# A change to a kernel

A Trainium2 kernel in Tile. Each change is traced through the code before it is run; then its result is given, and at the end why.

## The inputs

From the reference program:

~~~python
D_MODEL = 1024
BATCH = 1
SEQ = 256
DEPTH = 2
HEAD_DIM = 64
EPS = 1e-6
N_BRANCH = 3
CONV_WIDTH = D_MODEL
CONV_KERNEL = 31
RET_HEADS = 4
RET_QK_DIM = D_MODEL // RET_HEADS
RET_V_DIM = 2 * RET_QK_DIM
RET_CHUNK = 128
RET_THETA = 10000.0
ATTN_HEADS = D_MODEL // HEAD_DIM
ATTN_KV_HEADS = 4
ATTN_WINDOW = 128
ATTN_BLOCK = 128
ROPE_THETA = 500000.0
ROPE_DIM = HEAD_DIM // 4
IN_SPLITS = (
    2 * CONV_WIDTH,
    CONV_WIDTH,
    RET_HEADS * RET_QK_DIM,
    RET_HEADS * RET_QK_DIM,
    RET_HEADS * RET_V_DIM,
    RET_HEADS * RET_V_DIM,
    ATTN_HEADS * HEAD_DIM,
    ATTN_KV_HEADS * HEAD_DIM,
    ATTN_KV_HEADS * HEAD_DIM,
    ATTN_HEADS * HEAD_DIM,
    N_BRANCH * D_MODEL,
)
IN_WIDTH = sum(IN_SPLITS)
D_MIX = D_MODEL
N_Q_HEADS = 8
N_KV_HEADS = 2
GQA_GROUP = N_Q_HEADS // N_KV_HEADS
D_ATTN = N_Q_HEADS * HEAD_DIM
D_KV = N_KV_HEADS * HEAD_DIM
WINDOW = 128
ATT_BLOCK = 128
N_BUCKETS = 32
MAX_DISTANCE = 128
D_CONV = D_MIX // 4
CONV_WIDTH_2 = 3
def setup_inputs(seed=0):
    out = dict(first_inputs(seed))
    for name, value in second_inputs(seed + 1).items():
        if name != "x":
            out[name + "_2"] = value
    return out
def setup_inputs(seed=0):
    import zlib
    import numpy as np
    out = dict(_drawn_inputs(seed))
    spreads = {}
    factors = {'conv_b': 4.766,
     'conv_ln_g': 7.603,
     'conv_ln_b': 8.0,
     'q_norm_g': 8.0,
     'k_norm_g': 8.0,
     'attn_sink': 8.0,
     'norm1_g_2': 6.029,
     'norm2_g_2': 8.0,
     'q_norm_g_2': 8.0,
     'k_norm_g_2': 8.0,
     'attn_sink_2': 22.073,
     'sgu_b_2': 8.0,
     'out_norm_g_2': 6.944}
    for name, (base, spread) in spreads.items():
        noise = np.random.default_rng([zlib.crc32(name.encode()), seed]).standard_normal(out[name].shape)
        drawn = base * np.exp(spread * noise) if base else spread * noise
        out[name] = __import__('jax').numpy.asarray(drawn.astype(out[name].dtype))
    for name, factor in factors.items():
        out[name] = (out[name] * factor).astype(out[name].dtype)
    return out
~~~

## The kernel

This version passes the check below. Parts that the changes do not touch are left out, as marked.

~~~python
import math
from contextlib import ExitStack, nullcontext
import concourse.bass as bass
import concourse.tile as tile
from concourse import mybir
from concourse._compat import with_exitstack
F32 = mybir.dt.float32
F32R = mybir.dt.float32r
BF16 = mybir.dt.bfloat16
U32 = mybir.dt.uint32
I32 = mybir.dt.int32
AF = mybir.ActivationFunctionType
ALU = mybir.AluOpType
AX = mybir.AxisListType
PSUM = bass.MemoryType.PSUM
DRAM = bass.MemoryType.DRAM
P = 128
T = 256
D = 1024
KT = 8
DEPTH = 2
EPS = 1e-6
NEG = -1e30
RET_H = 4
LEAD = 420
MIX_ORDER = "0s12c3"
ORDER = False
PEER_NS, PEER_NI, ACT_T, AHEAD = 40, 12, 0, 2
UNORM = 2
HOLD, MARK = 2, 7
RAW_BUFS, HI_BUFS, LO_BUFS = 2, 3, 2
CONV_FIRST, CONV_STEP, TAPS, ADA_FIRST = 20, 4, 4, 38
W_IN_SLABS = (["ak", "av"] + [f"{n}{i}" for n in ("aq", "ag", "rq", "rk") for i in range(4)]
              + [f"{n}{i}" for n in ("cv", "rv", "rg") for i in range(8)]
              + [f"{n}{i}" for n in ("cg", "g0_", "g1_", "g2_") for i in range(4)])
@with_exitstack
def two_blocks_kernel(ctx: ExitStack, tc: tile.TileContext, ins: dict, out: bass.AP, stages=None):
    nc = tc.nc
    stages = stages or (("h", 0), ("h", 1), ("m", 0), ("p", 0), ("m", 1), ("p", 1))
    glob = ctx.enter_context(tc.tile_pool(name="glob", bufs=1))
    wpool = ctx.enter_context(tc.tile_pool(name="wpool", bufs=2))
    def const(name, shape, dt=F32, src=None, pool=glob):
        t = pool.tile(shape, dt, tag=name, name=name, bufs=1)
        nc.sync.dma_start(t, ins[name] if src is None else src)
        return t
    ident = const("ident", [P, P])
    ones_d = glob.tile([P, P], F32, tag="ones_d", name="ones_d")
    nc.vector.memset(ones_d, 1.0 / D)
    eps_c = glob.tile([P, 1], F32, tag="eps_c", name="eps_c")
    nc.vector.memset(eps_c, EPS)
    xT = glob.tile([P, KT, T], F32, tag="xT", name="xT")
    with tc.high_priority(offset=4 * LEAD):
        for k2 in range(KT // 2):
            nc.sync.dma_start(xT[:, 2 * k2:2 * k2 + 2, :], ins["xT"][:, 2 * k2:2 * k2 + 2, :])
    upool = ctx.enter_context(tc.tile_pool(name="upool", bufs=1))
    rinv = glob.tile([P, T], F32, tag="rinv", name="rinv")
    h_hi = glob.tile([P, KT, T], F32R, tag="h_hi", name="h_hi")
    h_lo = glob.tile([P, KT, T], F32R, tag="h_lo", name="h_lo")
    uid = [0]
    def nm(base):
        uid[0] += 1
        return f"{base}_{uid[0]}"
    def split(hi, lo, src):
        return nc.scalar.copy(hi, src), nc.vector.tensor_tensor(lo, src, hi.bitcast(F32), op=ALU.subtract)
    after = [None, None, 0, 0]
    def slab(src):
        with tc.high_priority(offset=LEAD):
            raw = wpool.tile([P, KT, 256], F32, tag="raw", name=nm("raw"), bufs=RAW_BUFS)
            nc.sync.dma_start(raw, src)
            hi = wpool.tile([P, KT, 256], F32R, tag="hi", name=nm("hi"), bufs=HI_BUFS)
            lo = wpool.tile([P, KT, 256], F32R, tag="lo", name=nm("lo"), bufs=LO_BUFS)
            with ExitStack() as es:
                after[2] += 1
                if after[0] is not None and HOLD < after[2] < HOLD + 5:
                    es.enter_context(tc.issue_after(after[0]))
                    es.enter_context(tc.issue_after(after[1]))
                nc.scalar.copy(hi, raw)
                nc.vector.tensor_tensor(lo, raw, hi.bitcast(F32), op=ALU.subtract)
        return hi, lo
    def mm_T(ps, w, act, k0=0, k1=KT):
        wh, wl = w
        ah, al = act
        for ct in range(2):
            c = slice(ct * P, (ct + 1) * P)
            for kt in range(k0, k1):
                s, e = kt == k0, kt == k1 - 1
                nc.tensor.matmul(ps[:, ct, :], wh[:, kt, c], ah[:, kt, :], start=s, stop=False)
                nc.tensor.matmul(ps[:, ct, :], wh[:, kt, c], al[:, kt, :], start=False, stop=False)
                m = nc.tensor.matmul(ps[:, ct, :], wl[:, kt, c], ah[:, kt, :], start=False, stop=e)
        return m
    def mm_R(ps, w, act):
        wh, wl = w
        ah, al = act
        for tt in range(2):
            c = slice(tt * P, (tt + 1) * P)
            for kt in range(KT):
                nc.tensor.matmul(ps[:, tt, :], ah[:, kt, c], wh[:, kt, :], start=kt == 0, stop=False)
                nc.tensor.matmul(ps[:, tt, :], ah[:, kt, c], wl[:, kt, :], start=False, stop=False)
                nc.tensor.matmul(ps[:, tt, :], al[:, kt, c], wh[:, kt, :], start=False, stop=kt == KT - 1)
    def u_tiles(dt=F32R):
        return [upool.tile([P, KT, T], dt, tag=t, name=nm(t)) for t in ("uh", "ul")]
    def rsqrt_wide(tmp, v, scale, r=None):
        t = tmp()
        r = tmp() if r is None else r
        nc.scalar.activation(t, v, AF.Sqrt, bias=eps_c, scale=scale)
        nc.vector.reciprocal(r, t)
        nc.vector.tensor_scalar(t, v, -0.5 * scale, -0.5 * EPS, op0=ALU.mult, op1=ALU.add)
        nc.vector.tensor_tensor(t, t, r, op=ALU.mult)
        nc.vector.tensor_tensor(t, t, r, op=ALU.mult)
        nc.vector.scalar_tensor_tensor(r, t, 1.5, r, op0=ALU.add, op1=ALU.mult)
        return r
    def rsqrt_small(pool, v, n, scale=1.0):
        ve, y, t = [pool.tile([P, 8], F32, tag=f"rs{i}", name=nm(f"rs{i}"))[:, :n] for i in range(3)]
        nc.vector.tensor_scalar(ve, v, scale, EPS, op0=ALU.mult, op1=ALU.add)
        nc.vector.tensor_scalar(y.bitcast(I32), ve.bitcast(I32), 1, None, op0=ALU.logical_shift_right)
        nc.vector.tensor_scalar(y.bitcast(I32), y.bitcast(I32), -1.0, float(0x5F3759DF), op0=ALU.mult, op1=ALU.add)
        for _ in range(3):
            nc.vector.scalar_tensor_tensor(t, ve, -0.5, y, op0=ALU.mult, op1=ALU.mult)
            nc.vector.tensor_tensor(t, t, y, op=ALU.mult)
            nc.vector.scalar_tensor_tensor(y, t, 1.5, y, op0=ALU.add, op1=ALU.mult)
        return y
    class Norm:
        def __init__(self, stage, ps, tmp, rt):
            self.ps, self.tmp, self.rt = ps, tmp, rt
            self.g, self.shift = gain(*stage)
            self.u = u_tiles()
        def acc(self, k2):
            with tc.high_priority(offset=LEAD + 100):
                self._acc(k2)
        def end(self):
            with tc.high_priority(offset=LEAD + 100):
                self._end()
            return self.u
        def _acc(self, k2):
            sq = self.tmp()
            nc.scalar.activation(sq, xT[:, 2 * k2:2 * k2 + 2, :], AF.Square)
            for k in range(2):
                nc.tensor.matmul(self.ps, ones_d, sq[:, k, :], start=(k2 == 0 and k == 0),
                                 stop=(k2 == KT // 2 - 1 and k == 1))
            for kt in (2 * k2, 2 * k2 + 1):
                g = self.g[:, kt:kt + 1]
                hi = self.u[0][:, kt, :]
                nc.scalar.activation(hi, xT[:, kt, :], AF.Copy, scale=g)
                nc.vector.scalar_tensor_tensor(self.u[1][:, kt, :], xT[:, kt, :], g, hi.bitcast(F32),
                                               op0=ALU.mult, op1=ALU.subtract)
        def _end(self):
            g, shift = self.g, self.shift
            r = rsqrt_wide(self.rt, self.ps, 1.0, rinv)
            for k2 in range(KT // 2):
                h = self.tmp()
                for k in range(2):
                    kt = 2 * k2 + k
                    nc.vector.scalar_tensor_tensor(h[:, k, :], xT[:, kt, :], g[:, kt:kt + 1], r,
                                                   op0=ALU.mult, op1=ALU.mult)
                    if shift is None:
                        a, d = split(h_hi[:, kt, :], h_lo[:, kt, :], h[:, k, :])
                    else:
                        sh = shift[:, kt:kt + 1]
                        a = nc.scalar.activation(h_hi[:, kt, :], h[:, k, :], AF.Identity, bias=sh)
                        d = nc.vector.scalar_tensor_tensor(h_lo[:, kt, :], h[:, k, :], sh, h_hi[:, kt, :].bitcast(F32),
                                                           op0=ALU.add, op1=ALU.subtract)
                    if kt == MARK:
                        after[:3] = [a.ins, d.ins, 0]
    def shift_bias(ps, pool, w, sh2):
        for ct in range(2):
            for kt in range(KT):
                for i in range(2):
                    nc.tensor.matmul(ps[:, ct, 0:2], w[i][:, kt, ct * P:(ct + 1) * P], sh2[:, kt, :],
                                     start=kt == 0 and i == 0, stop=kt == KT - 1 and i == 1)
        b = pool.tile([P, 2], F32, tag="sb", name=nm("sb"))
        nc.vector.tensor_reduce(b, ps[:, :, 0:2], axis=AX.X, op=ALU.add)
        return b
    rbc = rinv[:, None, :].to_broadcast([P, 2, T])
    def head_norm_R(pool, p, n, tag, nb, sqtag, sqb):
        qn = pool.tile([P, n, 64], F32, tag=tag, name=nm("qn"), bufs=nb)
        nc.scalar.copy(qn, p)
        sq = pool.tile([P, n, 64], F32, tag=sqtag, name=nm("hsq"), bufs=sqb)
        nc.scalar.activation(sq, qn, AF.Square)
        ss = pool.tile([P, 8], F32, tag="hss", name=nm("hss"))
        nc.vector.tensor_reduce(ss[:, :n], sq, axis=AX.X, op=ALU.add)
        r = rsqrt_small(pool, ss[:, :n], n, 1.0 / 64)
        nc.vector.tensor_tensor(qn, qn, r[:, :, None].to_broadcast([P, n, 64]), op=ALU.mult)
        return qn
    drp = ctx.enter_context(tc.tile_pool(name="drp", bufs=1, space=DRAM))
    h_layers = [l for k, l in stages if k == "h"]
    stages_m = [l for k, l in stages if k == "m"]
    if stages_m:
        tb_dram = [drp.tile([P, 383], F32, tag=f"tb{h}", name=f"tb{h}") for h in range(8)]
        g_dram = [drp.tile([13, P, T, 8], F32, tag=f"gd{i}", name=f"gd{i}") for i in range(DEPTH)]
    mods = {}
    if stages_m:
        for l in stages_m:
            mods[l] = glob.tile([P, 48], F32, tag=f"mod{l}", name=f"mod{l}")
            nc.sync.dma_start(mods[l], ins["b_ada"][l])
    gains = {}
    for k, l in stages:
        src = {"h": "norm_g", "m": "norm1_g", "p": "norm2_g"}[k]
        gains[k, l] = glob.tile([P, KT], F32, tag=f"gain{k}{l}", name=f"gain{k}{l}")
# ... lines 199 to 202 left out
    def gain(k, l):
        g = gains[k, l]
        if k == "h":
            return g, None
        while ada[l]:
            ada[l].pop(0)()
        o = 0 if k == "m" else 24
        nc.vector.scalar_tensor_tensor(g, mods[l][:, o + 8:o + 16], 1.0, g, op0=ALU.add, op1=ALU.mult)
        sh = mods[l][:, o:o + 8]
        sh2 = shifts[k, l] = glob.tile([P, KT, 2], F32R, tag=f"sh{k}{l}", name=f"sh{k}{l}")
        split(sh2[:, :, 0], sh2[:, :, 1], sh)
        return g, sh
    def ada_units(l, pool, cact):
        for j in range(48):
            def unit(j=j):
                w = pool.tile([P, D], F32, tag="S", name=nm("ada"), bufs=2)
                nc.sync.dma_start(w, ins["w_ada"][l, j])
                t = pool.tile([P, 1], F32, tag="adt", name=nm("adt"))
                nc.vector.scalar_tensor_tensor(w, w, 1.0, cact, op0=ALU.mult, op1=ALU.mult, accum_out=t)
                nc.vector.tensor_tensor(mods[l][:, j:j + 1], mods[l][:, j:j + 1], t, op=ALU.add)
            yield unit
    def toeplitz(pool, psum):
        relb = pool.tile([P, 1024], F32, tag="S", name="relb", bufs=2)[:32].rearrange("p (h c) -> p h c", h=8)
        ow = pool.tile([P, 1024], F32, tag="S", name="ow", bufs=2)
# ... lines 227 to 230 left out
        for h in range(8):
            pb = psum.tile([P, 512], F32, tag="sc", name=nm("ptb"), bufs=2)
            nc.tensor.matmul(pb[:, :383], relb[:, h, :], oneh, start=True, stop=True)
            row = pool.tile([P, 512], F32, tag="X", name=nm("row"), bufs=3)
            nc.vector.scalar_tensor_tensor(row[:, :383], pb[:, :383], 8.0, outw, op0=ALU.mult, op1=ALU.add)
            nc.scalar.dma_start(tb_dram[h], row[:, :383])
    def first_block(layers, following):
        with ExitStack() as bx:
            cp = bx.enter_context(tc.tile_pool(name="b1c", bufs=1))
            wk = bx.enter_context(tc.tile_pool(name="b1w", bufs=2))
            ps = bx.enter_context(tc.tile_pool(name="b1ps", bufs=2, space=PSUM))
# ... lines 242 to 244 left out
            if stages_m:
                cact = wk.tile([P, D], F32, tag="c_rows", name=nm("c_rows"), bufs=1)
# ... lines 247 to 250 left out
            norm = Norm(stages[0], ps.tile([P, 2, T], F32, tag="tr", name=nm("st"), bufs=2)[:, 0, :],
                        lambda: wk.tile([P, 2, T], F32, tag="X", name=nm("nx"), bufs=3),
                        lambda: wk.tile([P, T], F32, tag="w256", name=nm("rt"), bufs=2))
# ... lines 254 to 264 left out
    def hybrid(l, wk, psp, cst, uu, follow, toep, ada):
        def cc(name, shape):
            t = wk.tile(shape, F32, tag=name, name=nm(name), bufs=1)
            nc.sync.dma_start(t, ins[name][l])
            return t
        b_gate = cc("b_gate", [P, 24])
# ... lines 271 to 280 left out
        BUFS = {"A": 3, "Q": 4, "S": 2, "V": 1, "B": 2, "O": 3, "G": 2, "H": 2, "W": 1, "X": 3, "Y": 2}
        def tl(tag, shape=(P, 2, T)):
            return wk.tile(list(shape), F32, tag=tag, name=nm(tag), bufs=BUFS[tag])
        def bank(tag="mm"):
            return psp.tile([P, 2, T], F32, tag=tag, name=nm(tag), bufs={"mm": 3, "sc": 2, "tr": 2, "o": 1}[tag])
        lgam = wk.tile([P, 8], F32, tag="lgam", name=nm("lgam"), bufs=1)
# ... lines 287 to 289 left out
        for i, g in enumerate((qgr, kgr)):
            pair = []
            for n in ("rope_c", "rope_s"):
                t = wk.tile([P, 2, 16], F32, tag=f"{n}{i}", name=nm("rp"), bufs=1)
# ... lines 294 to 298 left out
        conv = wk.tile([P, KT, T], F32, tag="conv", name=nm("conv"), bufs=1)
        taps = []
        convs = list(range(KT))
        seen = [CONV_FIRST]
        def after_slab():
            for _ in range(2):
                if ada and nslab[0] > ADA_FIRST:
                    ada.pop(0)()
            for _ in range(TAPS):
                if taps:
                    taps.pop(0)()
            nslab[0] += 1
            if convs and nslab[0] >= seen[0]:
                seen[0] += CONV_STEP
                conv_unit(convs.pop(0))
        def z(name, orient="T", act=None):
            w = slab(ins["w_in"][l, W_IN_SLABS.index(name)])
            p = bank()
            (mm_T if orient == "T" else mm_R)(p, w, act or hh)
            return p
        def conv_unit(c, act=None):
# ... lines 320 to 324 left out
            sg = wk.tile([P, T], F32, tag="sg", name=nm("sg"))
            nc.scalar.activation(sg, p[:, 1, :], AF.Sigmoid)
            v = wk.tile([P, T + 30], F32, tag="cv", name=nm("cv"), bufs=2)
# ... lines 328 to 331 left out
            def tap(k):
                if k == 0:
                    nc.vector.tensor_scalar(a, v[:, :T], dw[:, c, 0:1], cb[:, c:c + 1], op0=ALU.mult, op1=ALU.add)
                else:
                    nc.vector.scalar_tensor_tensor(a, v[:, k:k + T], dw[:, c, k:k + 1], a, op0=ALU.mult, op1=ALU.add)
            taps.extend([lambda k=k: tap(k) for k in range(31)])
        def conv_norm():
# ... lines 339 to 354 left out
            r = rsqrt_wide(lambda: wk.tile([P, T], F32, tag="w256", name=nm("rt")), pv[:, 0, :], 1.0)
# ... lines 356 to 363 left out
        def operand():
            ops[0] += 1
            return [wk.tile([P, KT, T], F32R, tag=t, name=nm(t), bufs=1) for t in ("op_hi", "op_lo")] if ops[0] % 2 \
                else u_tiles()
        def silu_gate(name, tag="H"):
            p = z(name)
            g = tl(tag)
            nc.scalar.activation(g, p, AF.Silu)
            after_slab()
            return g
        merged = []
        def project(name, ops, b, first):
            for s in range(4):
                pg = z(f"g{b}_{s}")
                sg = tl("Y")
                for k in range(2):
                    col = b * 8 + 2 * s + k
                    nc.scalar.activation(sg[:, k, :], pg[:, k, :], AF.Sigmoid, bias=b_gate[:, col:col + 1])
                after_slab()
                p = bank()
                if len(ops) == 1:
                    mm_T(p, slab(ins[name][l, s]), ops[0])
                else:
                    for ct in range(2):
                        w = slab(ins[name][l, 2 * s + ct])
                        wh, wl = [x.rearrange("p k (h c) -> p (k h) c", h=2) for x in w]
                        for kt in range(2 * KT):
                            ah, al = [x[:, kt % KT, :] for x in ops[kt // KT]]
                            e = kt == 2 * KT - 1
                            nc.tensor.matmul(p[:, ct, :], wh[:, kt, :], ah, start=kt == 0, stop=False)
                            nc.tensor.matmul(p[:, ct, :], wh[:, kt, :], al, start=False, stop=False)
                            nc.tensor.matmul(p[:, ct, :], wl[:, kt, :], ah, start=False, stop=e)
                after_slab()
                if first:
                    merged.append(tl("Q"))
                m = merged[s]
                if first:
                    nc.vector.tensor_tensor(m, p, sg, op=ALU.mult)
                else:
                    nc.vector.tensor_tensor(sg, p, sg, op=ALU.mult)
                    nc.gpsimd.tensor_tensor(m, m, sg, op=ALU.add)
        def qk_R(name, rope, gcol, dst):
            p = z(name, "R")
            qn = head_norm_R(wk, p.rearrange("p a (h d) -> p (a h) d", h=4), 8, "Q", BUFS["Q"], "W", BUFS["W"])
            v = qn.rearrange("p (a h) d -> p a h d", a=2)
            c = wk.tile([P, 2, 4, 16], F32, tag="rc", name=nm("rc"))
            s = wk.tile([P, 2, 4, 16], F32, tag="rsn", name=nm("rsn"))
            nc.vector.tensor_tensor(c, v[:, :, :, 0:16], rope[0][:, :, None, :].to_broadcast([P, 2, 4, 16]), op=ALU.mult)
            nc.vector.tensor_tensor(s, v[:, :, :, 0:16], rope[1][:, :, None, :].to_broadcast([P, 2, 4, 16]), op=ALU.mult)
            nc.vector.tensor_tensor(v[:, :, :, 0:8], c[:, :, :, 0:8], s[:, :, :, 8:16], op=ALU.subtract)
            nc.vector.tensor_tensor(v[:, :, :, 8:16], c[:, :, :, 8:16], s[:, :, :, 0:8], op=ALU.add)
            pt = bank("tr")
            for k in range(2):
                for tt in range(2):
                    nc.tensor.transpose(pt[:, k, tt * P:(tt + 1) * P],
                                        qn[:, tt * 4 + 2 * k:tt * 4 + 2 * k + 2, :].rearrange("p a d -> p (a d)"), ident)
            nc.scalar.activation(dst, pt, AF.Copy, scale=gcol[:, 0:1])
            after_slab()
            return dst
        def attn_pair(s, k, qT, kT, va, gate):
            m = 2 * s + k
            kk = m // 4
            sc = tl("S", (P, 4, T))
            mx = wk.tile([P, 2, 2], F32, tag="mx", name=nm("mx"), bufs=3)
            for par in range(2):
                off = 64 * par
                pb = bank("sc")
                for it in range(2):
                    nc.tensor.matmul(pb[:, it, :], qT[off:off + 64, k, it * P:(it + 1) * P],
                                     kT[off:off + 64, kk, :], start=True, stop=True)
                for it in range(2):
                    nc.vector.tensor_tensor_reduce(sc[:, 2 * par + it, :], pb[:, it, :], cst["mask1"][:, it, :], 0.125,
                                                   sink[:, m, par:par + 1], ALU.add, ALU.max,
                                                   mx[:, par, it:it + 1])
            nc.vector.tensor_scalar(mx, mx, -1.0, None, op0=ALU.mult)
            es = wk.tile([P, 2, 2], F32, tag="es", name=nm("es"), bufs=3)
            nc.vector.tensor_tensor(es, mx, sink[:, m, :, None].to_broadcast([P, 2, 2]), op=ALU.add)
            sm = wk.tile([P, 2, 2], F32, tag="sm", name=nm("sm"), bufs=3)
            for par in range(2):
                for it in range(2):
                    q = 2 * par + it
                    nc.scalar.activation(sc[:, q, :], sc[:, q, :], AF.Exp, bias=mx[:, par, it:it + 1],
                                         accum_out=sm[:, par, it:it + 1])
            nc.scalar.activation(es, es, AF.Exp)
            nc.vector.tensor_tensor(sm, sm, es, op=ALU.add)
            nc.vector.reciprocal(sm, sm)
            po = bank("o")
            for par in range(2):
                off = 64 * par
                kv = 2 * kk + par
                for it in range(2):
                    q = 2 * par + it
                    nc.vector.tensor_scalar(sc[:, q, :], sc[:, q, :], sm[:, par, it:it + 1], None, op0=ALU.mult)
                pt = bank("tr")
                for jt in range(2):
                    for it in range(2):
                        nc.tensor.transpose(pt[:, jt, it * P:(it + 1) * P],
                                            sc[:, 2 * par + it, jt * P:(jt + 1) * P], ident)
                pT = tl("B")
                nc.scalar.copy(pT, pt)
                for jt in range(2):
                    nc.tensor.matmul(po[off:off + 64, 0, :], va[:, jt, kv * 64:(kv + 1) * 64], pT[:, jt, :],
                                     start=jt == 0, stop=jt == 1)
            nc.vector.tensor_tensor(gate[:, k, :], po[:, 0, :], gate[:, k, :], op=ALU.mult)
        for c in range(UNORM):
            conv_unit(convs.pop(0), uu)
            after_slab()
        kT = qk_R("ak", ropes[1], kgc, wk.tile([P, 2, T], F32, tag="kT", name=nm("kT"), bufs=1))
        pvv = z("av", "R")
        va = wk.tile([P, 2, T], F32, tag="va", name=nm("va"), bufs=1)
        nc.scalar.copy(va, pvv)
        after_slab()
        aop = operand()
        def attn_s(s):
            qT = qk_R(f"aq{s}", ropes[0], qgc, tl("Q"))
            gate = silu_gate(f"ag{s}", "G")
            for k in range(2):
                attn_pair(s, k, qT, kT, va, gate)
            split(aop[0][:, 2 * s:2 * s + 2, :], aop[1][:, 2 * s:2 * s + 2, :], gate)
        rops = [None, None]
        def ret_head(h):
            if h % 2 == 0:
                rops[h // 2] = operand()
            rot = []
            for s in range(2):
                p = z(("rq", "rk")[s] + str(h))
                tc_ = tl("X")
                ts_ = tl("X")
                nc.vector.tensor_tensor(tc_, p, cst["cos_r"][:, None, :].to_broadcast([P, 2, T]), op=ALU.mult)
                nc.vector.tensor_tensor(ts_, p, cst["sin_r"][:, None, :].to_broadcast([P, 2, T]), op=ALU.mult)
                o = tl("A")
                nc.gpsimd.tensor_tensor(o[:, 0, :], tc_[:, 0, :], ts_[:, 1, :], op=ALU.subtract)
                nc.gpsimd.tensor_tensor(o[:, 1, :], tc_[:, 1, :], ts_[:, 0, :], op=ALU.add)
                rot.append(o)
                after_slab()
            v = tl("V", (P, 2, 512))
            for s in range(2):
                p = z(f"rv{2 * h + s}", "R")
                nc.scalar.copy(v[:, :, s * T:(s + 1) * T], p)
                after_slab()
            dec = tl("X")
            db = tl("X")
            nc.scalar.activation(dec, cst["dist_f"], AF.Exp, scale=lgam[:, h:h + 1])
            nc.scalar.activation(db, cst["dist_b"], AF.Exp, scale=lgam[:, 4 + h:5 + h])
            nc.gpsimd.tensor_tensor(dec, dec, db, op=ALU.mult)
            sT = tl("O")
            pb = bank("sc")
            for jt in range(2):
                for k in range(2):
                    nc.tensor.matmul(pb[:, jt, :], rot[1][:, k, jt * P:(jt + 1) * P], rot[0][:, k, :],
                                     start=k == 0, stop=k == 1)
            nc.vector.scalar_tensor_tensor(sT, pb, 1.0 / 16, dec, op0=ALU.mult, op1=ALU.mult)
            gates = [silu_gate(f"rg{2 * h + i}") for i in range(2)]
            o_sb = []
            for it in range(2):
                po = bank("sc").rearrange("p a b -> p (a b)")
                for jt in range(2):
                    nc.tensor.matmul(po, sT[:, jt, it * P:(it + 1) * P], v[:, jt, :], start=jt == 0, stop=jt == 1)
                st = wk.tile([P, 6], F32, tag="bst", name=nm("bst"))
                nc.vector.bn_stats(st, po)
                mv = wk.tile([P, 2], F32, tag="bmv", name=nm("bmv"))
                nc.vector.bn_aggr(mv, st)
                r = rsqrt_small(wk, mv[:, 1:2], 1)
                nb = wk.tile([P, 1], F32, tag="nb", name=nm("nb"))
                nc.vector.scalar_tensor_tensor(nb, mv[:, 0:1], -1.0, r, op0=ALU.mult, op1=ALU.mult)
                o = tl("O", (P, 512))
                nc.scalar.activation(o, po, AF.Identity, bias=nb[:, 0:1], scale=r[:, 0:1])
                o_sb.append(o)
            op = rops[h // 2]
            for d2 in range(2):
                pt = bank("tr")
                for k in range(2):
                    for it in range(2):
                        dt_ = 2 * d2 + k
                        nc.tensor.transpose(pt[:, k, it * P:(it + 1) * P], o_sb[it][:, dt_ * P:(dt_ + 1) * P], ident)
                nc.vector.tensor_tensor(gates[d2], pt, gates[d2], op=ALU.mult)
                c0 = 4 * (h % 2) + 2 * d2
                split(op[0][:, c0:c0 + 2, :], op[1][:, c0:c0 + 2, :], gates[d2])
        attn_s(0)
        attn_s(1)
        ret_head(0)
        attn_s(2)
        attn_s(3)
        ret_head(1)
        project("w_attn_out", [aop], 2, True)
        ret_head(2)
        ret_head(3)
        conv_norm()
        project("w_ret_out", rops, 1, False)
        if toep:
            toeplitz(wk, psp)
        cop = operand()
        for s in range(4):
            g = silu_gate(f"cg{s}")
            nc.vector.tensor_tensor(g, g, conv[:, 2 * s:2 * s + 2, :], op=ALU.mult)
            split(cop[0][:, 2 * s:2 * s + 2, :], cop[1][:, 2 * s:2 * s + 2, :], g)
        project("w_conv_out", [cop], 0, False)
        mop = operand()
        for s in range(4):
            split(mop[0][:, 2 * s:2 * s + 2, :], mop[1][:, 2 * s:2 * s + 2, :], merged[s])
        norm = follow and Norm(follow, bank("tr")[:, 0, :], lambda: tl("X"),
                               lambda: wk.tile([P, T], F32, tag="w256", name=nm("rt")))
        for s in range(4):
            p = bank()
            mm_T(p, slab(ins["w_out"][l, s]), mop)
            xs = xT[:, 2 * s:2 * s + 2, :]
            nc.vector.tensor_tensor(xs, xs, p, op=ALU.add)
            if norm:
                norm.acc(s)
        return norm and norm.end()
    def mix(l, uu, follow):
        with ExitStack() as bx:
            wk = bx.enter_context(tc.tile_pool(name=f"mx{l}", bufs=2))
            psp = bx.enter_context(tc.tile_pool(name=f"mxp{l}", bufs=2, space=PSUM))
            mod = mods[l]
            def cc(name, shape, src=None):
                t = wk.tile(shape, F32, tag=name, name=nm(name), bufs=1)
                nc.scalar.dma_start(t, ins[name][l] if src is None else src)
                return t
            BUFS = {"A": 3, "S": 4, "B": 4, "X": 4, "Y": 6}
            def tl(tag, shape=(P, 2, T)):
                return wk.tile(list(shape), F32, tag=tag, name=nm(tag), bufs=BUFS[tag])
            def bank(tag="mm"):
                return psp.tile([P, 2, T], F32, tag=tag, name=nm(tag), bufs={"mm": 3, "sc": 2, "tr": 2, "o": 1}[tag])
            qg = cc("q_norm_g2", [P, 1])
            kg = cc("k_norm_g2", [P, 1])
            sink = cc("attn_sink2", [P, 8])
            convw = cc("conv_w", [P, 2, 3])
            sguw = cc("sgu_w", [P, 4, P])
            sgub = cc("sgu_b", [P, 2, P])
            ong = cc("out_norm_g", [P, KT])
            causal = cc("causal", [P, P], src=ins["causal"])
            toep = wk.tile([P, 8, T], F32, tag="toep", name=nm("toep"), bufs=1)
            for h in range(8):
                src = tb_dram[h]
                nc.scalar.dma_start(toep[:, h, :], bass.AP(tensor=src.tensor, offset=src.offset + 127,
                                                         ap=[[382, P], [1, T]]))
            hh = (h_hi, h_lo)
            nslab = [0]
            def z(i, orient="T"):
                w = slab(ins["w_in2"][l, i])
                p = bank()
                (mm_T if orient == "T" else mm_R)(p, w, hh)
                return p
            def zu(i):
                w = slab(ins["w_in2"][l, i])
                b = shift_bias(bank("sc"), wk, w, shifts["m", l])
                p = bank()
                mm_T(p, w, uu)
                t = tl("Y")
                nc.vector.tensor_tensor(t, p, rbc, op=ALU.mult)
                return t, b
            def conv_in():
                ccs, b = zu(5)
                for c in range(2):
                    nc.scalar.activation(ccs[:, c, :], ccs[:, c, :], AF.Identity, bias=b[:, c:c + 1])
                ch, b = zu(6)
                zp = wk.tile([P, 2, T + 2], F32, tag="zp", name=nm("zp"), bufs=1)
                nc.vector.memset(zp[:, :, 0:2], 0.0)
                for c in range(2):
                    nc.vector.scalar_tensor_tensor(zp[:, c, 2:], ch[:, c, :], b[:, c:c + 1], ccs[:, c, :],
                                                   op0=ALU.add, op1=ALU.mult)
                return zp
            zp = conv_in()
            pkv = z(0, "R")
            va = wk.tile([P, 2, P], F32, tag="va", name=nm("va"), bufs=1)
            nc.scalar.copy(va, pkv[:, :, P:])
            ks = wk.tile([P, 2, P], F32, tag="ks", name=nm("ks"), bufs=1)
            nc.scalar.copy(ks, pkv[:, :, :P])
            kn = head_norm_R(wk, ks.rearrange("p a (h d) -> p (a h) d", h=2), 4, "A", 3, "X", 4)
            kT = wk.tile([P, T], F32, tag="kT", name=nm("kT"), bufs=1)
            pt = bank("tr")
            for tt in range(2):
                nc.tensor.transpose(pt[:, 0, tt * P:(tt + 1) * P],
                                    kn[:, 2 * tt:2 * tt + 2, :].rearrange("p a d -> p (a d)"), ident)
            nc.scalar.activation(kT, pt[:, 0, :], AF.Copy, scale=kg[:, 0:1])
            qTs = []
            for s in range(2):
                p = z(1 + s, "R")
                qn = head_norm_R(wk, p.rearrange("p a (h d) -> p (a h) d", h=4), 8, "A", 3, "X", 4)
                pt = bank("tr")
                for k in range(2):
                    for tt in range(2):
                        nc.tensor.transpose(pt[:, k, tt * P:(tt + 1) * P],
                                            qn[:, tt * 4 + 2 * k:tt * 4 + 2 * k + 2, :].rearrange("p a d -> p (a d)"),
                                            ident)
                qT = wk.tile([P, 2, T], F32, tag="qT", name=nm("qT"))
                nc.scalar.activation(qT, pt, AF.Copy, scale=qg[:, 0:1])
                qTs.append(qT)
            ysq = wk.tile([P, 4, T], F32, tag="ysq", name=nm("ysq"), bufs=1)
            mop = (wk.tile([P, KT, T], F32R, tag="op_hi", name=nm("op_hi"), bufs=1),
                   wk.tile([P, KT, T], F32R, tag="op_lo", name=nm("op_lo"), bufs=1))
            def attn_head(m, par, po):
                off = 64 * par
                hd = 4 * par + m
                sk = sink[:, hd:hd + 1]
                pb = bank("sc")
                q = qTs[m // 2][off:off + 64, m % 2, :]
                k = kT[off:off + 64, :]
                nc.tensor.matmul(pb[:, 0, :P], q[:, 0:P], k[:, 0:P], start=True, stop=True)
                nc.tensor.matmul(pb[:, 1, :], q[:, P:], k, start=True, stop=True)
                s = tl("S")
                mx = wk.tile([P, 2], F32, tag="mx", name=nm("mx"), bufs=4)
                nc.vector.tensor_tensor_reduce(s[:, 0, :P], pb[:, 0, :P], toep[:, hd, P:], 0.125, sk,
                                               ALU.add, ALU.max, mx[:, 0:1])
                nc.vector.tensor_tensor_reduce(s[:, 1, :], pb[:, 1, :], toep[:, hd, :], 0.125, sk,
                                               ALU.add, ALU.max, mx[:, 1:2])
                nc.vector.tensor_scalar(mx, mx, -1.0, None, op0=ALU.mult)
                es = wk.tile([P, 2], F32, tag="es", name=nm("es"), bufs=4)
                nc.vector.tensor_scalar(es, mx, sk, None, op0=ALU.add)
                sm = wk.tile([P, 2], F32, tag="sm", name=nm("sm"), bufs=4)
                nc.scalar.activation(s[:, 0, :P], s[:, 0, :P], AF.Exp, bias=mx[:, 0:1], accum_out=sm[:, 0:1])
                nc.scalar.activation(s[:, 1, :], s[:, 1, :], AF.Exp, bias=mx[:, 1:2], accum_out=sm[:, 1:2])
                nc.scalar.activation(es, es, AF.Exp)
                nc.vector.tensor_tensor(sm, sm, es, op=ALU.add)
                nc.vector.reciprocal(sm, sm)
                nc.vector.tensor_scalar(s[:, 0, :P], s[:, 0, :P], sm[:, 0:1], None, op0=ALU.mult)
                nc.vector.tensor_scalar(s[:, 1, :], s[:, 1, :], sm[:, 1:2], None, op0=ALU.mult)
                pt = bank("tr")
                nc.tensor.transpose(pt[:, 0, :P], s[:, 0, :P], ident)
                nc.tensor.transpose(pt[:, 0, P:], s[:, 1, :P], ident)
                nc.tensor.transpose(pt[:, 1, P:], s[:, 1, P:], ident)
                pT = tl("B")
                nc.scalar.copy(pT[:, 0, :], pt[:, 0, :])
                nc.scalar.copy(pT[:, 1, P:], pt[:, 1, P:])
                vh = slice(par * 64, (par + 1) * 64)
                nc.tensor.matmul(po[off:off + 64, 0, :], va[:, 0, vh], pT[:, 0, :], start=True, stop=False)
                nc.tensor.matmul(po[off:off + 64, 0, P:], va[:, 1, vh], pT[:, 1, P:], start=False, stop=True)
            def head(m):
                po = bank("o")
                for par in range(2):
                    attn_head(m, par, po)
                g = ong[:, m:m + 1]
                nc.scalar.activation(ysq[:, m, :], po[:, 0, :], AF.Square)
                nc.scalar.activation(mop[0][:, m, :], po[:, 0, :], AF.Copy, scale=g)
                nc.vector.scalar_tensor_tensor(mop[1][:, m, :], po[:, 0, :], g, mop[0][:, m, :].bitcast(F32),
                                               op0=ALU.mult, op1=ALU.subtract)
            def out_norm(src, k0, n):
# ... lines 702 to 708 left out
                r = rsqrt_wide(lambda: wk.tile([P, T], F32, tag="w256", name=nm("rt")), pst[:, 0, :], 8.0 / n)
# ... lines 710 to 717 left out
            def sgu():
                psv = z(3, "R")
                sv = psv.rearrange("p a (g c) -> p (a g) c", g=4)
                mu = wk.tile([P, 8], F32, tag="smu", name=nm("mu"), bufs=4)
                nc.vector.tensor_reduce(mu, sv, axis=AX.X, op=ALU.add)
                nc.vector.tensor_scalar(mu, mu, 1.0 / 64, None, op0=ALU.mult)
                vn = wk.tile([P, 8, 64], F32, tag="vn", name=nm("vn"), bufs=1)
# ... lines 725 to 727 left out
                var = wk.tile([P, 8], F32, tag="smu", name=nm("var"), bufs=4)
# ... lines 729 to 745 left out
            def conv():
                pcb = z(7)
                yc = tl("Y")
                for c in range(2):
                    nc.vector.tensor_scalar(yc[:, c, :], zp[:, c, 0:T], convw[:, c, 0:1], None, op0=ALU.mult)
                    for j in range(1, 3):
                        nc.vector.scalar_tensor_tensor(yc[:, c, :], zp[:, c, j:j + T], convw[:, c, j:j + 1],
                                                       yc[:, c, :], op0=ALU.mult, op1=ALU.add)
                nc.vector.tensor_tensor(yc, yc, pcb, op=ALU.mult)
                out_norm(yc, 4, 2)
# ... lines 756 to 765 left out
            ra = rsqrt_wide(lambda: wk.tile([P, T], F32, tag="ra", name=nm("ra")), pst[:, 0, :], 2.0)
            norm = follow and Norm(follow, bank("tr")[:, 0, :], lambda: tl("X"),
                                   lambda: wk.tile([P, T], F32, tag="w256", name=nm("rt")))
# ... lines 769 to 784 left out
    def peer(l, uu, follow):
        NS, NI = PEER_NS, PEER_NI
        GS = 2 * NI
        NGR = (P - GS) // 8
        with ExitStack() as bx:
            wk = bx.enter_context(tc.tile_pool(name=f"pr{l}", bufs=2))
            psp = bx.enter_context(tc.tile_pool(name=f"prp{l}", bufs=2, space=PSUM))
            mod = mods[l]
            def bank(tag="mm"):
                return psp.tile([P, 2, T], F32, tag=tag, name=nm(tag), bufs=2)
            iotaf = wk.tile([P, P], F32, tag="iotaf", name=nm("iotaf"), bufs=1)
            nc.scalar.dma_start(iotaf, ins["iota"])
            hh = (h_hi, h_lo)
            ab = wk.tile([P, 2, T], BF16, tag="ab", name=nm("ab"), bufs=1)
            w3 = wk.tile([P, 3, T], BF16, tag="w3", name=nm("w3"), bufs=1)
            w3f = wk.tile([P, T], F32, tag="w3f", name=nm("w3f"), bufs=1)
            acti = wk.tile([P, GS, T], F32, tag="acti", name=nm("acti"), bufs=1)
            actl = wk.tile([P, 2 * (NS - NI - 8), T], F32, tag="actl", name=nm("actl"), bufs=1)
            last = [None]
            def in_order():
                return tc.issue_after(last[0].ins) if ORDER and last[0] is not None else nullcontext()
            def down(b2, dst):
                w = slab(ins["down"][l, b2])
                ps = bank()
                with in_order():
                    last[0] = mm_T(ps, w, hh)
                nc.scalar.activation(dst, ps, AF.Gelu)
            with ExitStack() as tx:
                tk = tx.enter_context(tc.tile_pool(name=f"tk{l}", bufs=2))
                tops = tk.tile([P, 2, 16, 16], F32, tag="tops", name=nm("tops"), bufs=1)
                topi = tk.tile([P, 2, 16, 16], U32, tag="topi", name=nm("topi"), bufs=1)
                topf = tk.tile([P, 2, 16, 16], F32, tag="topf", name=nm("topf"), bufs=1)
                bs = tk.tile([P, 2, 8, 16], F32, tag="bs", name=nm("bs"), bufs=1)
                bp = tk.tile([P, 2, 8, 16], U32, tag="bp", name=nm("bp"), bufs=1)
                def top16(vals, idx, src, work):
                    nc.vector.max(vals[:, 0:8], src)
                    nc.vector.max_index(idx[:, 0:8], vals[:, 0:8], src)
                    nc.vector.match_replace(work, vals[:, 0:8], src, -3.0e38)
                    nc.vector.max(vals[:, 8:16], work)
                    nc.vector.max_index(idx[:, 8:16], vals[:, 8:16], work)
                with tc.tile_pool(name=f"tt{l}", bufs=2) as tq:
                    for h in range(8):
                        w = slab(ins["w_pq"][l, h])
                        qT = tq.tile([P, 2, T], F32, tag="qT", name=nm("qT"))
                        if h < UNORM:
                            pb = psp.tile([P, 2, T], F32, tag="acc0", name=nm("pb"), bufs=1)
# ... lines 831 to 839 left out
                        sk = tq.tile([P, 2, P], F32, tag="sk", name=nm("sk"))
                        nc.scalar.dma_start(sk, ins["subk"][l, h])
                        pss = psp.tile([P, 4, P], F32, tag="g", name=nm("pss"))
# ... lines 843 to 846 left out
                        s = tq.tile([P, 4, P], F32, tag="s", name=nm("s"))
                        nc.scalar.copy(s, pss)
                        for p in range(2):
                            for tt in range(2):
                                wkk = tq.tile([P, P], F32, tag="mr", name=nm("mr"))
                                top16(tops[:, tt, 2 * h + p, :], topi[:, tt, 2 * h + p, :], s[:, p * 2 + tt, :], wkk)
                        cd = tq.tile([P, 2, 64], F32, tag="cd", name=nm("cd"))
# ... lines 854 to 859 left out
                        for tt in range(2):
                            cm = tq.tile([P, 64], F32, tag="cm", name=nm("cm"))
                            top16(bs[:, tt, h, :], bp[:, tt, h, :], cd[:, tt, :], cm)
                spare = u_tiles(F32)
                def saved(i):
                    t = spare[i // 4] if i < 8 else actl
                    k = 2 * (i % 4) if i < 8 else 2 * (i - 8)
                    return t[:, k:k + 2, :]
                for i in range(NI):
                    down(i, acti[:, 2 * i:2 * i + 2, :])
                dk = tx.enter_context(tc.tile_pool(name=f"dk{l}", bufs=2))
                nc.vector.tensor_copy(topf, topi)
                ti = [dk.tile([P, 2, P], I32, tag=f"ti{i}", name=nm("ti"), bufs=1) for i in range(2)]
                tf = [dk.tile([P, 2, P], F32, tag=f"tf{i}", name=nm("tf"), bufs=1) for i in range(3)]
                selb = dk.tile([P, 2, 2, P], BF16, tag="selb", name=nm("selb"), bufs=1)
# ... lines 875 to 887 left out
                jj = dk.tile([P, 16, P], BF16, tag="jj", name=nm("jj"), bufs=1)
                nc.scalar.copy(jj, iotaf[:, 0:16, None].to_broadcast([P, 16, P]))
                for tt in range(2):
                    res = dk.tile([P, 3, P], F32, tag="res", name=nm("res"))
                    for q in range(2):
                        tx_ = dk.tile([P, 16, 8, 16], BF16, tag="tx", name=nm("tx"))
                        nc.scalar.copy(tx_, topf[:, tt].rearrange("p (h q) j -> p q j h", q=2)[:, q, :, :, None]
                                       .to_broadcast([P, 16, 8, 16]))
                        eq = dk.tile([P, 16, P], BF16, tag="eq", name=nm("eq"))
# ... lines 897 to 901 left out
                    ex = dk.tile([P, 8, 16], F32, tag="ex", name=nm("ex"))
# ... lines 903 to 905 left out
                    se = dk.tile([P, 8], F32, tag="se", name=nm("se"))
# ... lines 907 to 910 left out
                    pt = psp.tile([P, 4, P], F32, tag="g", name=nm("ptr"))
# ... lines 912 to 915 left out
                    wr = dk.tile([P, P], F32, tag="wr", name=nm("wr"))
# ... lines 917 to 921 left out
            wu = bx.enter_context(tc.tile_pool(name=f"up{l}", bufs=2))
            NT = 8
            iota = wu.tile([P, P, NT], BF16, tag="iota", name=nm("iota"), bufs=1)
            nc.vector.tensor_copy(iota, iotaf[:, :, None].to_broadcast([P, P, NT]))
            stg = None
            for t8 in range(T // NT):
                tsl = slice(t8 * NT, (t8 + 1) * NT)
                oh = [wu.tile([P, P, NT], BF16, tag=g, name=nm("oh"), bufs=b)
# ... lines 930 to 941 left out
                if t8 % 2 == 0:
                    stg = wu.tile([P, NGR * 128], F32, tag="gt", name=nm("stg"), bufs=2).rearrange(
                        "p (g t b) -> p g t b", g=NGR, t=16)
                for q in range(NT // 4):
                    pg = psp.tile([P, 4, P], F32, tag="g", name=nm("pg"))
# ... lines 947 to 960 left out
            accs = [psp.tile([P, 512], F32, tag=f"acc{i}", name=nm("acc"), bufs=1) for i in range(4)]
            gtile = None
            wa_q = {}
            def late(b2):
# ... lines 965 to 967 left out
                else:
                    wa = wu.tile([P, 2, T], F32, tag="ua", name=nm("wa"), bufs=4)
                    down(b2, wa)
                if (2 * b2 - GS) % 8 == 0:
                    gtile = wu.tile([P, T, 8], F32, tag="gt", name=nm("gt"), bufs=2)
# ... lines 973 to 976 left out
            for b2 in range(64):
# ... lines 978 to 986 left out
                wah = wu.tile([P, 2, T], F32R, tag="ub", name=nm("wah"), bufs=2)
                wal = wu.tile([P, 2, T], F32R, tag="uc", name=nm("wal"), bufs=2)
# ... lines 989 to 1000 left out
            yR = wu.tile([P, 2, D], F32, tag="gt", name=nm("yR"), bufs=2)
# ... lines 1002 to 1004 left out
            norm = follow and Norm(follow, bank()[:, 0, :], lambda: wu.tile([P, 2, T], F32, tag="ua", name=nm("nx"), bufs=4),
                                   lambda: wu.tile([P, T], F32, tag="ud", name=nm("rt"), bufs=2))
            for c in range(KT):
                pt = psp.tile([P, 512], F32, tag="g", name=nm("pty"))
# ... lines 1009 to 1023 left out
def _layout(inputs):
    import numpy as np
    f = np.float32
    A = {k: np.asarray(v) for k, v in inputs.items()}
    o = {}
    def slabs(w):
        L, K, N = w.shape
        w = w.reshape(L, 8, 128, N // 256, 256)
        return np.ascontiguousarray(w.transpose(0, 3, 2, 1, 4))
    def cols(v):
        v = v.reshape(v.shape[:-1] + (-1, 128))
        return np.ascontiguousarray(np.swapaxes(v, -1, -2))
    def bc(v):
        return np.ascontiguousarray(np.broadcast_to(v[:, None], (v.shape[0], 128) + v.shape[1:]))
# ... lines 1038 to 1040 left out
    def angles(theta, half):
        inv = np.power(f(theta), -np.arange(half, dtype=f) / f(half)).astype(f)
        return (inv[:, None] * pos[None, :]).astype(f)
# ... lines 1044 to 1051 left out
    def jt(m):
        return np.ascontiguousarray(m.reshape(2, 128, 256).transpose(1, 0, 2).astype(f))
# ... lines 1054 to 1061 left out
    def s256(v, k):
        return v[k * 256:(k + 1) * 256]
# ... lines 1064 to 1082 left out
    for n in "qk":
        g = A[f"{n}_norm_g"]
        o[f"{n}g_row"] = bc(g[:, :16])
        o[f"{n}g_col"] = np.tile(np.concatenate([np.ones((2, 16), f), g[:, 16:]], 1), (1, 2))[:, :, None]
# ... lines 1087 to 1099 left out
    o["q_norm_g2"] = np.tile(A["q_norm_g_2"], (1, 2))[:, :, None]
    o["k_norm_g2"] = np.tile(A["k_norm_g_2"], (1, 2))[:, :, None]
# ... lines 1102 to 1130 left out
def kernel(**inputs):
# ... lines 1132 to 1136 left out
    for name, a in _layout(inputs).items():
        a = np.ascontiguousarray(a)
        arrays[f"in_{name}_dram"] = a
        args[name] = nc.dram_tensor(f"in_{name}_dram", a.shape, mybir.dt.from_np(a.dtype), kind="ExternalInput").ap()
    out = nc.dram_tensor("out_0_dram", (P, KT, T), F32, kind="ExternalOutput").ap()
# ... lines 1142 to 1147 left out
~~~

## The check

Each version is built for the chip and then run in the instruction-level simulator with its race detector on. The run must end, and the outputs must be finite and agree with the reference within bounds. A version can fail by a data race, a semaphore race, a deadlock, NaN or inf, wrong values, a read of memory that it has not written, or a refusal by the build. The simulator fills memory that was never written with NaN and refuses most reads of bytes that still belong to an earlier tile. Tile gives a tile its slot at its first write; tiles of one tag take their slots in the order in which the code first writes them, while other ready work may be reordered; a deadlock over slots is found when the kernel is built. The race detector takes semaphore waits and drains, with what follows from them, as order. Queue order serves between TensorE's matmuls and transposes, except in the row-tile case below; on another engine it does not order a compute instruction's write after an earlier compute instruction's read, whatever the distance. It also counts as data races, when nothing orders them, two engines on one PSUM bank and 32-partition quadrant, reads included; two matmuls from different row tiles of one tiling mode into one bank and quadrant; and two Pool instructions in which different Q7 cores both read or both write the same 16 partitions, the cores being counted from each operand's start partition. A wait on an engine's compute instruction covers its earlier compute instructions. Most reads of SBUF or PSUM bytes last written under another tensor's name are refused, padding included.

## Change 1, to the kernel above

~~~diff
--- before.py
+++ after.py
@@ -29,7 +29,7 @@
 UNORM = 2
 HOLD, MARK = 2, 7
 RAW_BUFS, HI_BUFS, LO_BUFS = 2, 3, 2
-CONV_FIRST, CONV_STEP, TAPS, ADA_FIRST = 20, 4, 4, 38
+CONV_FIRST, CONV_STEP, TAPS, ADA_FIRST = 14, 4, 5, 38
 W_IN_SLABS = (["ak", "av"] + [f"{n}{i}" for n in ("aq", "ag", "rq", "rk") for i in range(4)]
               + [f"{n}{i}" for n in ("cv", "rv", "rg") for i in range(8)]
               + [f"{n}{i}" for n in ("cg", "g0_", "g1_", "g2_") for i in range(4)])
@@ -540,11 +540,11 @@
                 c0 = 4 * (h % 2) + 2 * d2
                 split(op[0][:, c0:c0 + 2, :], op[1][:, c0:c0 + 2, :], gates[d2])
         attn_s(0)
+        ret_head(0)
         attn_s(1)
-        ret_head(0)
         attn_s(2)
+        ret_head(1)
         attn_s(3)
-        ret_head(1)
         project("w_attn_out", [aop], 2, True)
         ret_head(2)
         ret_head(3)
~~~

### Trace

1. Hunk 1 changes `CONV_FIRST` 20→14 and `TAPS` 4→5. These set when `after_slab` calls `conv_unit` (tags "mm", "sg", "cv", tile `conv`) and how many tap instructions it issues per slab. Hunk 2 turns attn0, attn1, ret0, attn2, attn3, ret1 into attn0, ret0, attn1, attn2, ret1, attn3. It touches the rotations of Q, G, S, B, A, V, O, H, X, banks sc/tr/o, `rops` and the slab order.

2. Slab count. Two unnormalised conv units give nslab 2, and ak and av give 4. New order: attn0 5-6, ret0 7-12, attn1 13-14, attn2 15-16, ret1 17-22, attn3 23-24, first project 25-32, ret2 33-38, ret3 39-44. The remaining six units fire at 14, 18, 22, 26, 30, 34. Before they fired at 20, 24, 28, 32, 36, 40. All eight therefore exist before `conv_norm()` in both versions.

3. Does "cv" (bufs=2) deadlock? Unit n needs unit n-2's taps issued earlier in the code. Start: 31-5=26, +31-5=52. Twelve more slabs pop up to 60, so the queue is empty at 14. Backlog before each unit if nothing else drains: 0 at 14, 11 at 18, 22 at 22, 33 at 26. At 26 unit 5 wants unit 3's slot, and 33 exceeds 31, so two taps of unit 3 would come later than the write that needs their tile's slot. That alone would be a cycle.

4. Test of that count on the passing constants: 0 at 20, 15 at 24, 30 at 28, 45 at 32. There 14 taps of unit 3 would be outstanding, a worse cycle. As that version builds, the unprinted part of `conv_unit` must issue taps before the new `cv` is written, down to at most 31 left. A drain that brings 45 to a safe level also brings 33 there, since the backlog is smaller at every unit from unit 3 on. Those lines are left out; the inference rests on the passing counts.

5. Leftovers for `conv_norm`: the last unit is now at 34, with ten slabs of five pops after it (50), against four slabs of four (16) after unit 40. Fewer remain at the same point. The closing drain in `conv_norm` is left out, but its load shrinks. The taps of one unit keep order k=0..30, because `taps` is a FIFO list, so values do not change.

6. What is held when a unit fires? At 14 it is inside `silu_gate("ag1", "G")`, after `nc.scalar.activation(g, p, AF.Silu)`: `p` is read, and only qT (Q) and g (G) live. At 18 it is after rk1, with the two A tiles live of three. At 22 it is in the second rg1, with sT (O), v (V) and two H live; `pb` in "sc" was already read by `scalar_tensor_tensor(sT, pb, ...)`. At 26 and 30 it is in `project` after the second `after_slab`, where one "mm" bank `p` is pending and the unit takes another of three. At 34 it is after rk2. The unit's printed tags never meet these rotations; "mm" keeps room.

7. Does the operand alternation shift? `aop = operand()` comes before any head. `rops[0]` is created in ret_head(0), `rops[1]` in ret_head(2), after the attention project has read aop. The creation sequence is unchanged, so aop and `rops[0]` stay in opposite pairs whichever parity the unseen start of `ops` gives. If `rops[0]` takes uh/ul, its first write is at the end of ret_head(0), after both `conv_unit(..., uu)` calls in the code. The reads of uu precede it.

8. Are data ready? ret_head(0) uses hh, `lgam`, `cst` and its own slabs; nothing comes from attn_s(1). ret_head(1) writes `op[0][:, 4:8, :]` of `rops[0]`, made by head 0 before it. attn_s(3) fills `aop` columns 6:8 just before project reads them. All eight columns are written.

9. Slot rotations. Q (4): each qk_R takes qn and qT, both finished within attn_s. The four `merged` tiles now follow attn_s(3) directly, whose Q reads all stand earlier, so this is a wait, not a cycle. S (2) has no sc alive across an `after_slab`. Ada units still start above 38, past all attention, so S sharing is as before. V (1), H (2), O (3) are used by ret heads alone here and finish inside each head.

10. Slab holding: `HOLD < after[2] < HOLD + 5` catches slabs 3-6: ak, av, aq0, ag0. Neither hunk changes these, and their target is the earlier norm. raw/hi/lo are still used in code order, with no slab's hi or lo kept across the next slab.

11. Pool work keeps operands starting at partition 0, so each core stays on its own 16 partitions. PSUM pools and tags are unchanged; no new sharing arises. No allocation grows.

12. Weighing: no fault was found. The riskiest new access is unit 5's write to "cv" at slab 26, closed by the passing backlog of 45 that the same unseen code must already reduce. A pass is the expected result.

Verdict before the run: it passes the check (chance of passing: 90 in 100).

### Result

The version passed the check.

## Why change 1 passed

A near version deadlocked:

~~~text
DeadlockException: Deadlock detected!
Tile b_gate_843_6735 (needed by I-6736, InstDMACopy from kernel.py::268) is waiting for a slot of tag 'b_gate' of pool 'b1w' (bufs=1); all of that tag's slots are held by b_gate_14_202.
Tile conv_ln_g_846_6741 (needed by I-6742, InstDMACopy from kernel.py::268) is waiting for a slot of tag 'conv_ln_g' of pool 'b1w' (bufs=1); all of that tag's slots are held by conv_ln_g_17_208.
Tile conv_ln_b_847_6743 (needed by I-6744, InstDMACopy from kernel.py::268) is waiting for a slot of tag 'conv_ln_b' of pool 'b1w' (bufs=1); all of that tag's slots are held by conv_ln_b_18_210.
[cut]
~~~

From that version to this one:

~~~diff
--- before.py
+++ after.py
@@ -30,5 +30,5 @@
 HOLD, MARK = 2, 7
 RAW_BUFS, HI_BUFS, LO_BUFS = 2, 3, 2
-CONV_FIRST, CONV_STEP, TAPS, ADA_FIRST = 20, 4, 4, 38
+CONV_FIRST, CONV_STEP, TAPS, ADA_FIRST = 14, 4, 5, 38
 W_IN_SLABS = (["ak", "av"] + [f"{n}{i}" for n in ("aq", "ag", "rq", "rk") for i in range(4)]
               + [f"{n}{i}" for n in ("cv", "rv", "rg") for i in range(8)]
@@ -543,8 +543,7 @@
         ret_head(0)
         attn_s(1)
+        attn_s(2)
         ret_head(1)
-        attn_s(2)
         attn_s(3)
-        ret_head(2)
         project("w_attn_out", [aop], 2, True)
         ret_head(2)
~~~

`operand()` hands out two pairs of single-slot tiles in turn, `op_hi`/`op_lo` and the pair of `u_tiles()`. The sequence is safe because `aop` is first, `rops[0]` second, and `rops[1]` is made by the one `ret_head(2)` after `project("w_attn_out", [aop], 2, True)`. It reuses aop's pair once aop's last reader has been written, and both rops then stay live together for `w_ret_out`.

The near version has an extra `ret_head(2)` before that project. It makes a third operand; the later call makes a fourth, on rops[0]'s pair, and overwrites `rops[1]`. `project("w_ret_out", rops, 1, False)` reads both in each accumulation. The fourth cannot be written until rops[0]'s last read at s=3, yet the s=0 matmuls need the fourth and hold their slab slots meanwhile: a cycle by the code's slot rule.

The shown message names layer 0's `b_gate`, `conv_ln_g` and `conv_ln_b`, still held when the next layer asks. `b_gate` is read by the sigmoids in `project`, so this is likely the downstream symptom; the operand tiles are not in the printed part. Deadlock at build gives no program, so the chip is not reached.

The trace in hindsight. The forecast was right. Step 7 decided it: the creation sequence of operands is unchanged and `rops[1]` follows the attention project. Step 3's "That alone would be a cycle" is not shown by the code: the printed taps of unit 3 depend on nothing of unit 5, and ready work may be reordered, so printed lines give only a wait. Step 4's "must issue taps" falls with it; it also rested on left-out lines of `conv_unit`. Step 12's choice of unit 5 as the riskiest write falls too: step 3's own count, carried on, gives a backlog of 44 before unit 6 at slab 30 and 55 before unit 7 at slab 34. Step 6's "second rg1" is `rg3`, from `rg{2 * h + i}` with h=1. The slab counts, firings 14 to 34, backlogs 33 and 45, and drains 50 and 16 recount correctly. The pass settles the cv doubt for this build, not its mechanism.

To carry over. When calls that draw from an alternating pair of single-slot tiles are moved or duplicated, number the draws and check that operands read together never share a pair, and that each reused pair's last reader stands before the new writes.
